# A change to a kernel

A Trainium2 kernel in raw Bass. Each change is traced through the code before it is run; then its result is given, and at the end why.

## The inputs

From the reference program:

~~~python
D_MODEL = 1024
BATCH = 1
SEQ = 512
DEPTH = 1
DEC_BATCH = 8
DEC_SEQ = 4
PAST_LEN = 4096
PAGE_SIZE = 128
MLSTM_WIDTH = D_MODEL // 2
MLSTM_HEADS = 4
MLSTM_DK = MLSTM_WIDTH // MLSTM_HEADS
MLSTM_DV = MLSTM_WIDTH // MLSTM_HEADS
CONV_WIDTH = D_MODEL - MLSTM_WIDTH
CONV_KERNEL = 31
CONV_GROUPS = 8
MIX_WIDTH = MLSTM_WIDTH + CONV_WIDTH
CHUNK = 64
IN_COLS = 4 * MLSTM_WIDTH + 2 * MLSTM_HEADS + 2 * CONV_WIDTH
PEER_HEADS = 8
N_KEYS = 128
N_EXPERTS = N_KEYS * N_KEYS
PEER_TOPK = 16
PEER_KEY_DIM = 256
PEER_HALF = PEER_KEY_DIM // 2
PEER_BLOCK = 256
EPS = 1e-6
kernel_name = 'hymba_mlstm_conformer_peer_step'
_drawn_inputs = setup_inputs
def setup_inputs(seed: int = 0) -> dict:
    key = jax.random.key(seed)
    ks = jax.random.split(key, 24)
    f32 = jnp.float32
    nrm = lambda k, s: jax.random.normal(k, s, dtype=f32)
    x_prompt = nrm(ks[0], (BATCH, SEQ, D_MODEL))
    x_sample = nrm(ks[1], (DEC_BATCH, DEC_SEQ, D_MODEL))
    state_C = 0.1 * nrm(ks[2], (DEPTH, DEC_BATCH, MLSTM_HEADS, MLSTM_DK, MLSTM_DV))
    state_n = 0.5 * nrm(ks[3], (DEPTH, DEC_BATCH, MLSTM_HEADS, MLSTM_DK))
    state_m = nrm(ks[4], (DEPTH, DEC_BATCH, MLSTM_HEADS))
    state_conv = 0.5 * nrm(ks[5], (DEPTH, DEC_BATCH, CONV_KERNEL - 1, CONV_WIDTH))
    norm_mix = 1.0 + 0.02 * nrm(ks[6], (DEPTH, D_MODEL))
    w_in = nrm(ks[7], (DEPTH, D_MODEL, IN_COLS)) * D_MODEL ** -0.5
    b_i = 0.1 * nrm(ks[8], (DEPTH, MLSTM_HEADS))
    b_f = 3.0 + 0.5 * nrm(ks[9], (DEPTH, MLSTM_HEADS))
    b_gates = jnp.concatenate([b_i, b_f], axis=-1)
    w_dw = nrm(ks[10], (DEPTH, CONV_KERNEL, CONV_WIDTH)) * CONV_KERNEL ** -0.5
    b_dw = 0.02 * nrm(ks[11], (DEPTH, CONV_WIDTH))
    gn_gain = 1.0 + 0.02 * nrm(ks[12], (DEPTH, CONV_WIDTH))
    gn_bias = 0.02 * nrm(ks[13], (DEPTH, CONV_WIDTH))
    w_out = nrm(ks[14], (DEPTH, MIX_WIDTH, D_MODEL)) * MIX_WIDTH ** -0.5
    norm_ffn = 1.0 + 0.02 * nrm(ks[15], (DEPTH, D_MODEL))
    w_query = nrm(ks[16], (DEPTH, D_MODEL, PEER_HEADS * PEER_KEY_DIM)) * D_MODEL ** -0.5
    keys1 = nrm(ks[17], (DEPTH, PEER_HEADS, N_KEYS, PEER_HALF)) * PEER_HALF ** -0.5
    keys2 = nrm(ks[18], (DEPTH, PEER_HEADS, N_KEYS, PEER_HALF)) * PEER_HALF ** -0.5
    u_experts = nrm(ks[19], (DEPTH, N_EXPERTS, D_MODEL)) * D_MODEL ** -0.5
    v_experts = 0.1 * nrm(ks[20], (DEPTH, N_EXPERTS, D_MODEL))
    norm_final = 1.0 + 0.02 * nrm(ks[21], (D_MODEL,))
    return {'x_prompt': x_prompt, 'x_sample': x_sample,
            'state_C': state_C, 'state_n': state_n, 'state_m': state_m, 'state_conv': state_conv,
            'norm_mix': norm_mix, 'w_in': w_in, 'b_gates': b_gates, 'w_dw': w_dw, 'b_dw': b_dw,
            'gn_gain': gn_gain, 'gn_bias': gn_bias, 'w_out': w_out, 'norm_ffn': norm_ffn,
            'w_query': w_query, 'keys1': keys1, 'keys2': keys2, 'u_experts': u_experts,
            'v_experts': v_experts, 'norm_final': norm_final}
def setup_inputs(seed=0):
    import zlib
    import numpy as np
    out = dict(_drawn_inputs(seed))
    spreads = {}
    factors = {'b_dw': 3.539, 'gn_gain': 5.921, 'gn_bias': 7.27, 'norm_ffn': 8.0, 'norm_final': 2.741}
    for name, (base, spread) in spreads.items():
        noise = np.random.default_rng([zlib.crc32(name.encode()), seed]).standard_normal(out[name].shape)
        drawn = base * np.exp(spread * noise) if base else spread * noise
        out[name] = __import__('jax').numpy.asarray(drawn.astype(out[name].dtype))
    for name, factor in factors.items():
        out[name] = (out[name] * factor).astype(out[name].dtype)
    return out
~~~

## The kernel

This version passes the check below. Parts that the changes do not touch are left out, as marked.

~~~python
import concourse.bass as bass
from concourse import mybir
from contextlib import ExitStack
D = 1024
KC = D // 128
SEQ, NB, NT = 512, 8, 4
NS = NB * NT
H = 4
CC = 4
TAPS = 31
HIST = TAPS - 1
QC = 16
PH = 8
TOPK = 16
PICKS = PH * TOPK
# ... lines 16 to 18 left out
PAIRS = [(0, 1, 16, 0), (1, 1, 8, 16), (2, 1, 5, 24), (3, 1, 4, 29), (4, 1, 3, 33), (5, 3, 2, 36), (8, 8, 1, 42)]
CAND = 50
HITS = 8
# ... lines 22 to 27 stand in the diff
N_W = N_IN + N_OUT + QC
W_SLOTS = 4
KINDS_IN = [("g", c) if h == 0 else ("a", c) for c in range(CC) for h in range(2)] + \
           [(kind, c) for kind in "kqvo" for c in range(H)]
PAUSE = 18
U_SLOTS, V_SLOTS = 8, 4
N_PICK = [PICKS * NS // 128] + [PICKS] * 4
FIRST_PICK = [sum(N_PICK[:t]) for t in range(5)]
# ... lines 36 to 41 stand in the diff
    jobs = []
    for g, tiles in enumerate(GROUPS):
        jobs += [("xT", t, half) for t in tiles for half in range(2)]
        jobs += [("gate_i", g), ("gate_f", g)]
        jobs += [("in", g, i) for i in range(N_IN)]
# ... lines 47 to 56 stand in the diff
        self.engine, self.sem, self.n = engine, sem, 0
    def __call__(self, ins):
        self.n += 1
# ... lines 60 to 63 left out
def build(nc, a, o):
# ... lines 65 to 67 left out
    J = pp_jobs()
    with ExitStack() as ctx:
# ... lines 70 to 73 left out
        def view(region_, at, **dims):
            n = 1
            for d in dims.values():
                n *= d
            flat = region_[:, at:at + n]
            if len(dims) == 1:
                return flat
            names = " ".join(dims)
            return flat.rearrange(f"p ({names}) -> p {names}", **dims)
        W = sb("w_ring", [128, W_SLOTS, KC, 128])
        x = sb("x_res", [128, 5, D])
        xn = sb("x_normed", [128, 4, D])
        xnT = sb("x_normed_T", [128, KC, GMAX])
# ... lines 87 to 89 left out
        up = sb("u_prompt", [128, CC, HIST + GMAX])
        mixT = sb("mix_T", [128, KC, GMAX])
        region = sb("region", [128, 3 * QC * 128])
        qT = view(region, 0, h=H, n=GMAX)
        kT = view(region, H * GMAX, h=H, n=GMAX)
# ... lines 95 to 101 stand in the diff
        V = [v_ring[:, s * D:(s + 1) * D] for s in range(V_SLOTS)]
        Cs = view(u_ring, 0, h=H, b=NB, e=128)
        us = view(v_ring, 0, c=CC, b=NB, w=HIST + NT)
        vm = [view(v_ring, 1088 + 1024 * i, b=NB, e=128) for i in range(2)]
        BT = view(v_ring, 3136, h=H, n=NS)
        Cp = sb("C_prompt", [128, H, 128])
        keys = sb("keys_T", [128, QC, 128])
# ... lines 109 to 164 left out
        cols = sb("cols", [128, 4, H])
# ... lines 166 to 175 left out
        yps = ctx.enter_context(nc.psum_tensor("y", [128, D], f32))
# ... lines 177 to 182 left out
        w_land = [sem(f"w_land{s}") for s in range(W_SLOTS)]
        consts = sem("consts")
        pp_full, pp_free = sem("pp_full"), [sem(f"pp_free{i}") for i in range(2)]
# ... lines 186 to 188 left out
        mix_c, conv_done, hist_ready = sem("mix_c"), sem("conv_done"), sem("hist_ready")
# ... lines 190 to 195 left out
        sumsq2, xn_ready = sem("sumsq2"), sem("xn_ready")
        spread_x = sem("spread_x")
        scores_read, picked = sem("scores_read"), sem("picked")
# ... lines 199 to 208 left out
        def filled(eng, job):
            eng.wait_ge(pp_full, J[job] + 1)
        def evacuated(eng, job):
            eng.wait_ge(pp_free[J[job] % 2], J[job] // 2 + 1)
        def bank(job):
# ... lines 214 to 224 stand in the diff
            def load_x(t):
                rows = TILES[t][0]
                src = a["x_sample"] if t == 0 else a["x_prompt"][(t - 1) * 128:t * 128, :]
# ... lines 228 to 235 stand in the diff
            sp.dma_start(wg[:, :, :], a["w_gates"]).then_inc(ld_small, 16)
            sp.dma_start(bi[:, :], a["b_gates"][0:H, :]).then_inc(ld_small, 16)
            sp.dma_start(bf[:, :], a["b_gates"][H:2 * H, :]).then_inc(ld_small, 16)
            for n in range(W_SLOTS):
                load_w(n)
            for dst, name in ((wdw[:, :, :], "w_dw"), (bdw[:, :], "b_dw"), (gng[:, :], "gn_gain"),
                              (gnb[:, :], "gn_bias"), (m0[:, :], "state_m"), (nsm[:, :, :], "state_n"),
                              (us[:, :, :, 0:HIST], "conv_hist")):
                sp.dma_start(dst, a[name]).then_inc(ld_small, 16)
            for t in (2, 3, 4):
                load_x(t)
# ... lines 247 to 253 stand in the diff
            sp.wait_ge(cs_added, H)
# ... lines 255 to 264 stand in the diff
            sp.wait_ge(att_done, 5)
            sp.dma_start(o["C_p"], Cp[:, :, :]).then_inc(out_p, 16)
            sp.dma_start(o["n_p"], npr[:, :]).then_inc(out_p, 16)
# ... lines 268 to 274 stand in the diff
                dst = o["y_s"] if t == 0 else o["y_p"][(t - 1) * 128:t * 128, :]
                sp.dma_start(dst, x[0:TILES[t][0], t, :]).then_inc(out_y, 16)
            sp.wait_ge(out_y, 16 * 5)
            sp.wait_ge(out_s, 16 * 4)
            sp.wait_ge(out_p, 16 * 4)
        @block.gpsimd
        def _(pool):
# ... lines 282 to 335 left out
            def gathers(*streams):
# ... lines 337 to 339 left out
                with pool.Fori(0, blocks // 2) as i:
                    for h in range(2):
                        for kind, t, lo, _ in streams:
                            src = idx[:, t % 3, :]
                            pool.tensor_copy(rings[kind][1][:, h, :],
                                             src[:, ds(i * 2 * BLOCK + (lo + h) * BLOCK, BLOCK)]).then_inc(staged, 1)
                        pool.wait_ge(staged, i * 2 * n + (base + (h + 1) * n))
                        for r in range(BLOCK):
                            for kind, t, lo, _ in streams:
                                table, now, ring, slots, land, freed = rings[kind]
                                s = r % slots
                                pool.wait_ge(freed, i * 2 * BLOCK + ((lo + h) * BLOCK + r + FIRST_PICK[t] + 1))
# ... lines 352 to 371 left out
            src = idx[:, 4 % 3, :]
            with pool.Fori(0, N_PICK[4] // 16) as i:
                n_pe, n_dve = 0, 0
                for r in range(16):
                    if r % BLOCK == 0:
                        pool.wait_ge(u_free, i * LAST_DVE + (u_first + U_SLOTS - LAST_DVE // 2 + n_dve))
                        pool.tensor_copy(last_idx[:, r:r + BLOCK], src[:, ds(i * 16 + r, BLOCK)]).then_inc(staged, 1)
                        pool.wait_ge(staged, i * 2 + (turns[0] + r // BLOCK + 1))
# ... lines 380 to 393 left out
        def _(pe):
            def job(name):
                n = J[name]
                if n >= 2:
                    pe.wait_ge(pp_free[n % 2], n // 2)
                return pp[n % 2]
            def transposes(name, src, rows, cols_of, count):
                p = job(name)
                for i in range(count):
                    ins = pe.transpose(p[:, i * 128:i * 128 + rows], cols_of(src, i), ident[0:rows, 0:rows])
                ins.then_inc(pp_full, 1)
# ... lines 405 to 425 stand in the diff
                    rows = TILES[t][0]
                    pe.wait_ge(xs_ready, t + 1)
                    for half in range(2):
                        transposes(("xT", t, half), x4n if t == 4 else xn[0:rows, XN_SLOT[t], :], rows,
                                   lambda s, i, half=half: s[:, (4 * half + i) * 128:(4 * half + i + 1) * 128], 4)
                for t in GROUPS[g]:
                    for half in range(2):
                        evacuated(pe, ("xT", t, half))
                if g == 0:
                    pe.wait_ge(ld_small, 16 * 11)
                for kind, at in (("gate_i", 0), ("gate_f", H)):
                    p = job((kind, g))
                    for k in range(KC):
                        ins = pe.matmul(p[0:H, 0:WIDTH[g]], wg[:, k, at:at + H], xnT[:, k, 0:WIDTH[g]],
                                        start=(k == 0), stop=(k == KC - 1))
                    ins.then_inc(pp_full, 1)
# ... lines 442 to 448 stand in the diff
                for c in range(CC):
                    p = job(("mean", g, c))
                    pe.matmul(p[:, 0:n], halves[:, :], cv[:, c, 0:n], start=True, stop=True).then_inc(pp_full, 1)
                for c in range(CC):
                    pe.wait_ge(squared, CC * g + c + 1)
                    p = job(("var", g, c))
                    pe.matmul(p[:, 0:n], halves[:, :], ct[:, c, 0:n], start=True, stop=True).then_inc(pp_full, 1)
            def attention(t):
                rows, col, g = TILES[t]
                nb = NB if t == 0 else 1
                slot = t - GROUPS[g][0]
                span = slice(col, col + rows)
# ... lines 461 to 497 left out
                ins.then_inc(pp_full, 1)
# ... lines 499 to 508 left out
                if t:
                    for h in range(H):
                        pe.matmul(pC[:, h * 128:(h + 1) * 128], kw[:, h, :], v[:, slot, h, :], start=True, stop=True)
                    for h in range(H):
                        ins = pe.matmul(pS[:, DN + h:DN + h + 1], kw[:, h, :], ones[:, :], start=True, stop=True)
# ... lines 514 to 525 stand in the diff
                    pe.wait_ge(cs_added, h)
                for half in range(2):
                    pe.matmul(yps[:, half * 512:(half + 1) * 512], kwS[:, h, :],
                              vm[h % 2][0:NS, 4 * half:4 * half + 4, :].rearrange("p b e -> p (b e)"),
# ... lines 530 to 559 stand in the diff
                if t:
                    pe.wait_ge(y_ready, t)
                for half in range(2):
                    pe.matmul(yps[0:rows, half * 512:(half + 1) * 512], ident[0:rows, 0:rows],
                              x[0:rows, t, half * 512:(half + 1) * 512], start=True, stop=True, skip_group_check=True)
                first = FIRST_PICK[t]
                turn = LAST_PE if t == 4 else BLOCK
                with pe.Fori(0, pe_picks(t) // turn) as i:
                    for r in range(turn):
                        s = r % V_SLOTS
                        pe.wait_ge(v_land[s], i * (16 * turn // V_SLOTS) + 16 * (first // V_SLOTS + r // V_SLOTS + 1))
                        pe.wait_ge(diag_ready, i * turn + (first + r + 1))
                        for half in range(2):
                            ins = pe.matmul(yps[0:rows, half * 512:(half + 1) * 512], diag[:, s, 0:rows],
                                            V[s][:, half * 512:(half + 1) * 512], start=False, stop=True,
                                            skip_group_check=True)
                        ins.then_inc(v_done, 1)
            pe.wait_ge(consts, N_CONST)
            inputs(0)
            project_inputs(0, range(PAUSE, N_IN))
            evacuated(pe, ("in", 0, N_IN - 1))
            evacuated(pe, ("in", 0, N_IN - 2))
# ... lines 582 to 599 stand in the diff
        def _(act):
            step = Steps(act, s_act)
            A = act.activation
            def norm1(g):
# ... lines 604 to 610 left out
                A(ss[:, 0, lo:hi], ss[:, 0, lo:hi], ACT.Sqrt, bias=eps[:, :], scale=1.0 / D).then_inc(sumsq1, 1)
            def scale_x(g):
                act.wait_ge(rstd1, g + 1)
                for t in GROUPS[g]:
                    rows = TILES[t][0]
                    dst = x4n if t == 4 else xn[0:rows, XN_SLOT[t], :]
                    if t == 4:
                        act.wait_ge(vm_ready, H)
                    A(dst, x[0:rows, t, :], ACT.Copy, scale=rstd[0:rows, 0, t:t + 1]).then_inc(xs_ready, 1)
            def spread_T(name, t, half, gain):
                rows, col, _ = TILES[t]
                job = (name, t, half)
                filled(act, job)
                if gain:
                    for i in range(4):
                        k = 4 * half + i
                        ins = A(xnT[:, k, col:col + rows], bank(job)[:, i * 128:i * 128 + rows], ACT.Copy, scale=gmix[:, k:k + 1])
                else:
                    ins = A(xnT[:, 4 * half:4 * half + 4, col:col + rows],
                            bank(job)[:, :].rearrange("p (i n) -> p i n", i=4)[:, :, 0:rows], ACT.Copy)
# ... lines 631 to 637 stand in the diff
                    for half in range(2):
                        spread_T("xT", t, half, True)
                for at, (kind, bias) in enumerate((("gate_i", bi), ("gate_f", bf))):
# ... lines 641 to 649 stand in the diff
                n = WIDTH[g]
                act.wait_ge(neg_f, g + 1)
                step(A(lf[:, 0:n], lf[:, 0:n], ACT.Exp))
                step.done()
                A(lf[:, 0:n], lf[:, 0:n], ACT.Ln, bias=1.0).then_inc(log_f, 1)
            def input_chunks(g, chunks):
                n = WIDTH[g]
                for i in chunks:
                    kind, c = KINDS_IN[i]
                    if g == 1 and kind == "k" and c == 0:
                        act.wait_ge(scores_read, 2)
# ... lines 661 to 674 left out
                    else:
                        dst, f = (v, ACT.Copy) if kind == "v" else (sigo, ACT.Sigmoid)
# ... lines 677 to 681 left out
                    ins.then_inc(free(job), 1)
            def exp_rows(t):
# ... lines 684 to 687 left out
                A(decR[:, 0:nb], decR[:, 0:nb], ACT.Exp).then_inc(rows_exp, 1)
            def mixer(g):
                n = WIDTH[g]
                for c in range(CC):
                    act.wait_ge(centred, CC * g + c + 1)
                    A(ct[:, c, 0:n], cv[:, c, 0:n], ACT.Square).then_inc(squared, 1)
                for c in range(CC):
                    job = ("var", g, c)
                    filled(act, job)
                    A(ct[:, c, 0:n], bank(job)[:, 0:n], ACT.Sqrt, bias=eps[:, :]).then_inc(free(job), 1)
                for c in range(CC):
                    act.wait_ge(normed, CC * g + c + 1)
                    A(mixT[:, CC + c, 0:n], cv[:, c, 0:n], ACT.Silu, bias=gnb[:, c:c + 1], scale=gng[:, c:c + 1]).then_inc(mix_c, 1)
                for t in GROUPS[g]:
                    rows, col, _ = TILES[t]
                    if t == 0:
                        act.wait_ge(att_b, 1)
                        A(BT, pB[:, 0:H * NS].rearrange("p (h n) -> p h n", h=H), ACT.Copy).then_inc(bt_copied, 1)
                    act.wait_ge(att_e, t + 1)
                    for h in range(H):
                        ins = A(att[0:rows, h, 0:rows], att[0:rows, h, 0:rows], ACT.Exp, bias=cols[0:rows, 0, h:h + 1])
                    ins.then_inc(att_w, 1)
                    if t + 1 in GROUPS[g]:
                        exp_rows(t + 1)
                    job = ("hT", t)
# ... lines 713 to 742 stand in the diff
            def gates(t):
                n = N_PICK[t]
                s = sub[:, t % 2, 0:n]
                act.wait_ge(u_free, U_SLOTS + FIRST_PICK[t] + n)
                step(A(s, s, ACT.Exp))
                A(dots[:, t % 2, 0:n], dots[:, t % 2, 0:n], ACT.Gelu).then_inc(z_act, 1)
            def diagonals(t):
                src = fold if t == 0 else ident
# ... lines 751 to 754 left out
                with act.Fori(0, pe_picks(t) // turn) as i:
                    for r in range(turn):
                        pick = r + r // 3 if t == 4 else r
                        act.wait_ge(v_done, i * turn + (first + r + 1))
                        A(diag[:, r % V_SLOTS, 0:w], src[:, 0:w], ACT.Copy,
                          scale=z[:, t % 2, ds(i * (16 if t == 4 else BLOCK) + pick, 1)]).then_inc(diag_ready, 1)
            def final(t):
# ... lines 762 to 765 left out
                src = acc if t == 4 else yps
                step(A(x[0:rows, t, :], src[0:rows, :], ACT.Square, accum_out=ss[0:rows, 2, t:t + 1]))
                step.done()
# ... lines 769 to 789 stand in the diff
                if t < 4:
                    gates(t + 1)
                final(t)
        @block.vector
        def _(dve):
# ... lines 795 to 797 left out
            def conv(g, pair):
                if g == 0:
                    parts = [(us, slice(0, NS), True), (up, slice(NS, WIDTH[0]), False)]
                else:
                    parts = [(up, slice(0, GMAX), False)]
# ... lines 803 to 820 left out
            def root1(g):
                dve.wait_ge(sumsq1, g + 1)
                lo, hi = GROUPS[g][0], GROUPS[g][-1] + 1
                dve.reciprocal(rstd[:, 0, lo:hi], ss[:, 0, lo:hi]).then_inc(rstd1, 1)
            def mixer_first(g):
# ... lines 826 to 835 left out
                for pair in range(2):
                    two = slice(2 * pair, 2 * pair + 2)
                    last = 4 * pair + 3
# ... lines 839 to 865 left out
            def rows_of(t):
                rows, col, g = TILES[t]
                b, gg, M, gx = (R[:, i, 0:rows] for i in (0, 1, 2, 6))
                span = slice(col, col + rows)
# ... lines 870 to 876 left out
                if sample:
# ... lines 878 to 884 left out
                    last = bt(M)[:, :, NT - 1:NT]
# ... lines 886 to 904 left out
            def attention(t):
                rows, col, g = TILES[t]
# ... lines 907 to 944 left out
                dve.tensor_tensor(den[0:rows, :], den[0:rows, :], pS[0:rows, DA:DA + H], ALU.add).then_inc(den_read, 1)
# ... lines 946 to 972 left out
            def sample_states():
                def masked(h):
                    dve.tensor_tensor(vm[h % 2][0:NS], bc(v[0:NS, 0, h, :], 1, [NS, NB, 128]),
                                      bc(bmask[:, :], 2, [NS, NB, 128]), ALU.mult).then_inc(vm_ready, 1)
                masked(0)
                for h in range(H):
# ... lines 979 to 984 left out
                    step(dve.tensor_tensor(nsm[:, h, :], nsm[:, h, :], dh, ALU.mult))
                    step.done()
                    dve.wait_ge(cs_new, h + 1)
# ... lines 988 to 1004 stand in the diff
                step(dve.reciprocal(rstd[0:rows, 1, t:t + 1], ss[0:rows, 1, t:t + 1]))
                step.done()
                if t == 0:
                    dve.wait_ge(ld_gains, 16)
# ... lines 1009 to 1020 stand in the diff
                    for c in chunks:
                        step(dve.max(topv[:, c, k], s[:, c, :]))
# ... lines 1023 to 1030 left out
                if part == 3 or t == 0:
                    step.done()
                    dve.tensor_copy(topf[:, 0:chunks[-1] + 1], topu[:, 0:chunks[-1] + 1]).then_inc(scores_read, 1)
                    dve.wait_ge(scores_read, t + 1)
            def candidates(t):
# ... lines 1036 to 1040 left out
                for out, src in ((cand, vals), (ceid, first)):
                    for i, ni, nj, at in PAIRS:
                        shape = [128, nh, ni, nj]
                        dst = out[:, 0:nh, at:at + ni * nj]
# ... lines 1045 to 1071 left out
            def experts_of(t, part):
                half = N_PICK[t] // TOPK // 2
# ... lines 1074 to 1084 left out
            def routing(t):
                return ([lambda p=p: top_lists(t, p) for p in range(4 if t else 1)] + [lambda: candidates(t)] +
                        [lambda p=p: experts_of(t, p) for p in range(2)])
            def dot_products(t, lo, hi):
                first = FIRST_PICK[t]
                if t == 0:
                    dve.wait_ge(spread_x, 48)
                    dve.wait_ge(xn_ready, 1)
                with dve.Fori(lo, hi) as i:
                    for r in range(BLOCK):
                        dve.wait_ge(u_land[r], i * 16 + 16 * (first // BLOCK + 1))
                        dve.scalar_tensor_tensor(out=U[r], in0=U[r], scalar=1.0, in1=xn[:, XN_SLOT[t], :],
                                                 op0=ALU.mult, op1=ALU.mult,
                                                 accum_out=dots[:, t % 2, ds(i * BLOCK + r, 1)]).then_inc(u_free, 1)
            def half_block(t, block, half):
                first = FIRST_PICK[t] + block * BLOCK
                for r in range(4 * half, 4 * half + 4):
                    pick = block * BLOCK + r
                    dve.wait_ge(u_land[r], 16 * (first // BLOCK + 1))
                    dve.scalar_tensor_tensor(out=U[r], in0=U[r], scalar=1.0, in1=xn[:, XN_SLOT[t], :],
                                             op0=ALU.mult, op1=ALU.mult,
                                             accum_out=dots[:, t % 2, pick:pick + 1]).then_inc(u_free, 1)
            def gates(t):
                n = N_PICK[t]
                nh = n // TOPK
                s = sub[:, t % 2, 0:n].rearrange("p (h k) -> p h k", k=TOPK)
                zt = z[:, t % 2, 0:n]
                dve.wait_ge(z_act, t + 1)
                if t >= 2:
                    dve.wait_ge(diag_ready, FIRST_PICK[t - 1])
                step(dve.tensor_reduce(zsum[:, 0:nh], s, AX.X, ALU.add))
                step.done()
                step(dve.reciprocal(zsum[:, 0:nh], zsum[:, 0:nh]))
                step.done()
                step(dve.tensor_tensor(zt.rearrange("p (h k) -> p h k", k=TOPK), s, bc(zsum[:, 0:nh], 2, [128, nh, TOPK]), ALU.mult))
                step.done()
                dve.tensor_tensor(zt, zt, dots[:, t % 2, 0:n], ALU.mult).then_inc(z_ready, 1)
            def last_rows():
# ... lines 1123 to 1125 left out
                with dve.Fori(0, N_PICK[4] // 16) as i:
                    for r in range(LAST_DVE):
                        dve.wait_ge(u_land[r], i * 16 + 16 * (land + 1))
                        dve.wait_ge(share, i * LAST_DVE + (r + 1))
                        dve.scalar_tensor_tensor(out=acc, in0=U[r], scalar=z[:, 0, ds(i * 16 + 4 * r + 3, 1)],
                                                 in1=acc, op0=ALU.mult, op1=ALU.add).then_inc(share, 1)
# ... lines 1132 to 1134 left out
                dve.wait_ge(share, 1 + N_PICK[4] * LAST_DVE // 16)
                dve.tensor_tensor(acc, acc, yps[:, :], ALU.add).then_inc(last_sum, 1)
            def final(t):
# ... lines 1138 to 1143 left out
                src = acc if t == 4 else yps
                dve.scalar_tensor_tensor(out=x[0:rows, t, :], in0=src[0:rows, :], scalar=rstd[0:rows, 2, t:t + 1],
                                         in1=gain[0:rows, :], op0=ALU.mult, op1=ALU.mult).then_inc(y_ready, 1)
            dve.wait_ge(consts, N_CONST)
            dve.memset(credit[:, 0:1], 0.0).then_inc(u_free, U_SLOTS)
            dve.memset(credit[:, 1:2], 0.0).then_inc(v_done, V_SLOTS)
            root1(0)
            dve.wait_ge(ld_small, 16 * 11)
            mixer_first(0)
            root1(1)
            dve.tensor_copy(up[:, :, 0:HIST], up[:, :, 128:128 + HIST]).then_inc(hist_ready, 1)
            group_norm(0)
            for t in GROUPS[0]:
# ... lines 1157 to 1192 stand in the diff
            for t in range(2, 5):
                parts = routing(t + 1) if t < 4 else []
                at = 0
                for part, end in zip(parts, (2, 3, 5, 7, 8, 10, 11)):
# ... lines 1197 to 1204 left out
def kernel(x_prompt, x_sample, state_C, state_n, state_m, state_conv, norm_mix, w_in, b_gates, w_dw, b_dw,
# ... lines 1206 to 1214 left out
    part = {"q": wi[:, 0:w], "k": wi[:, w:2 * w], "v": wi[:, 2 * w:3 * w], "o": wi[:, 3 * w:4 * w],
            "a": wi[:, 4 * w + 2 * H:4 * w + 2 * H + w], "g": wi[:, 4 * w + 2 * H + w:]}
    part = {name: chunks(p) for name, p in part.items()}
    w_all = np.concatenate([np.stack([part[kind][c] for kind, c in KINDS_IN]), chunks(w_out[0]), chunks(w_query[0])])
    chan = lambda p: p.reshape(CC, 128).T
    ins = {
        "x_sample": x_sample.reshape(NS, D), "x_prompt": x_prompt[0],
        "w_all": w_all,
        "w_gates": wi[:, 4 * w:4 * w + 2 * H].reshape(KC, 128, 2 * H).transpose(1, 0, 2),
        "b_gates": b_gates[0].reshape(2 * H, 1),
        "gain_mix": norm_mix[0].reshape(KC, 128).T,
# ... lines 1226 to 1237 left out
    ins = {name: np.ascontiguousarray(p) for name, p in ins.items()}
# ... lines 1239 to 1254 left out
~~~

## The check

Each version is built for the chip and then run in the instruction-level simulator with its race detector on. The run must end, and the outputs must be finite and agree with the reference within bounds. A version can fail by a data race, a semaphore race, a deadlock, NaN or inf, wrong values, a read of memory that it has not written, or a refusal by the build. The simulator fills memory that was never written with NaN and refuses most reads of bytes that still belong to an earlier tile.

## Change 1, to the kernel above

~~~diff
--- before.py
+++ after.py
@@ -22,6 +22,9 @@
 TILES = [(NS, 0, 0), (128, NS, 0), (128, 0, 1), (128, 128, 1), (128, 256, 1)]
 GROUPS = [(0, 1), (2, 3, 4)]
 WIDTH = [NS + 128, 384]
+SETS = [(0,), (1,), (2, 3, 4)]
+SET_OF = [0, 1, 2, 2, 2]
+SET_COLS = [slice(0, NS), slice(NS, NS + 128), slice(0, 384)]
 GMAX = 384
 XN_SLOT = [0, 1, 2, 3, 0]
 N_IN, N_OUT = 24, 8
@@ -36,6 +39,13 @@
 BLOCK = 8
 LAST_PE, LAST_DVE = 12, 4
 LEAD = 4
+W_JOBS = []
+for _s, _tiles in enumerate(SETS):
+    if _s != 1:
+        W_JOBS += [(("in", _s // 2, i), i) for i in range(N_IN)]
+    W_JOBS += [(("out", _s, j), N_IN + j) for j in range(N_OUT)]
+    W_JOBS += [(("query", _s, c), N_IN + N_OUT + c) for c in range(QC)]
+W_TURN = {job: n for n, (job, _) in enumerate(W_JOBS)}
 def pe_picks(t):
     return N_PICK[t] * LAST_PE // 16 if t == 4 else N_PICK[t]
 def pp_jobs():
@@ -47,10 +57,11 @@
         jobs += [("mean", g, c) for c in range(CC)] + [("var", g, c) for c in range(CC)]
         for t in tiles:
             jobs += [("kTr", t), ("hT", t)]
-        jobs += [("out", g, j) for j in range(N_OUT)]
-        jobs += [("x2T", t, half) for t in tiles for half in range(2)]
-        for c in range(QC):
-            jobs += [("query", g, c), ("score", g, c)]
+        for s in (0, 1) if g == 0 else (2,):
+            jobs += [("out", s, j) for j in range(N_OUT)]
+            jobs += [("x2T", t, half) for t in SETS[s] for half in range(2)]
+            for c in range(QC):
+                jobs += [("query", s, c), ("score", s, c)]
     return {name: n for n, name in enumerate(jobs)}
 class Steps:
     def __init__(self, engine, sem):
@@ -95,7 +106,8 @@
         cv = view(region, 2 * H * GMAX, c=CC, n=GMAX)
         ct = view(region, 3 * H * GMAX, c=CC, n=GMAX)
         score = view(region, 0, t=3, c=QC, k=128)
-        qry = mixT[:, 0:2, :]
+        scoreS = view(region, 3 * H * GMAX, c=QC // 4, k=128)
+        qry = [mixT[:, 0:2, 2 * 128:2 * 128 + NS], mixT[:, 0:2, 0:128], mixT[:, 0:2, :]]
         u_ring = sb("u_ring", [128, U_SLOTS * D])
         v_ring = sb("v_ring", [128, V_SLOTS * D])
         U = [u_ring[:, s * D:(s + 1) * D] for s in range(U_SLOTS)]
@@ -214,11 +226,6 @@
             return pp[J[job] % 2]
         def free(job):
             return pp_free[J[job] % 2]
-        def weight_job(n):
-            g, i = divmod(n, N_W)
-            if i < N_IN:
-                return "in", g, i
-            return ("out", g, i - N_IN) if i < N_IN + N_OUT else ("query", g, i - N_IN - N_OUT)
         block = ctx.enter_context(nc.Block())
         @block.sync
         def _(sp):
@@ -228,8 +235,8 @@
                 sp.dma_start(x[0:rows, t, :], src).then_inc(ld_x[t], 16)
             def load_w(n):
                 if n >= W_SLOTS:
-                    sp.wait_ge(pp_full, J[weight_job(n - W_SLOTS)] + 1)
-                sp.dma_start(W[:, n % W_SLOTS, :, :], a["w_all"][n % N_W]).then_inc(w_land[n % W_SLOTS], 16)
+                    sp.wait_ge(pp_full, J[W_JOBS[n - W_SLOTS][0]] + 1)
+                sp.dma_start(W[:, n % W_SLOTS, :, :], a["w_all"][W_JOBS[n][1]]).then_inc(w_land[n % W_SLOTS], 16)
             load_x(0)
             load_x(1)
             sp.dma_start(gmix[:, :], a["gain_mix"]).then_inc(ld_small, 16)
@@ -247,7 +254,13 @@
             sp.dma_start(Cs, a["state_C"]).then_inc(ld_state, 16)
             sp.dma_start(keys[:, :, :], a["keys_T"]).then_inc(ld_keys, 16)
             sp.dma_start(gain[:, :], a["norm_ffn"].broadcast_to([128, D])).then_inc(ld_gains, 16)
-            for n in range(W_SLOTS, N_W):
+            spread, states, late = W_TURN["query", 0, 4], W_TURN["out", 1, 1], W_TURN["query", 2, 4]
+            for n in range(W_SLOTS, spread):
+                load_w(n)
+            sp.wait_ge(xn_ready, 1)
+            for s in range(1, 4):
+                sp.dma_start(xn[NS * s:NS * (s + 1), 0, :], xn[0:NS, 0, :]).then_inc(spread_x, 16)
+            for n in range(spread, states):
                 load_w(n)
             sp.wait_ge(u_ready, 2)
             sp.dma_start(o["conv_s"], us[:, :, :, NT:NT + HIST]).then_inc(out_s, 16)
@@ -255,10 +268,7 @@
             sp.dma_start(o["C_s"], Cs).then_inc(out_s, 16)
             sp.dma_start(o["n_s"], nsm[:, :, :]).then_inc(out_s, 16)
             sp.dma_start(o["m_s"], m0[:, :]).then_inc(out_s, 16)
-            sp.wait_ge(xn_ready, 1)
-            for s in range(1, 4):
-                sp.dma_start(xn[NS * s:NS * (s + 1), 0, :], xn[0:NS, 0, :]).then_inc(spread_x, 16)
-            for n in range(N_W, 2 * N_W - QC + W_SLOTS):
+            for n in range(states, late):
                 load_w(n)
             sp.wait_ge(u_ready, 4)
             sp.dma_start(o["conv_p"], up[:, :, GMAX:GMAX + HIST]).then_inc(out_p, 16)
@@ -268,7 +278,7 @@
             sp.dma_start(o["m_p"], mprev[:, :]).then_inc(out_p, 16)
             sp.wait_ge(xn_ready, 5)
             sp.dma_start(gain[:, :], a["norm_final"].broadcast_to([128, D])).then_inc(ld_gains, 16)
-            for n in range(2 * N_W - QC + W_SLOTS, 2 * N_W):
+            for n in range(late, len(W_JOBS)):
                 load_w(n)
             for t in range(5):
                 sp.wait_ge(y_ready, t + 1)
@@ -405,21 +415,19 @@
             def weights(n):
                 pe.wait_ge(w_land[n % W_SLOTS], 16 * (n // W_SLOTS + 1))
                 return W[:, n % W_SLOTS, :, :]
-            def project(name, g, n, actT, rows_out):
-                w = weights(n)
+            def project(name, tiles, cols, actT, rows_out):
+                w = weights(W_TURN[name])
                 p = job(name)
                 if rows_out:
-                    parts = [(i, TILES[t][0], TILES[t][1]) for i, t in enumerate(GROUPS[g])]
-                else:
-                    parts = [(0, 128, 0)]
-                for i, rows, col in parts:
-                    for k in range(KC):
-                        if rows_out:
+                    for i, t in enumerate(tiles):
+                        rows, col, _ = TILES[t]
+                        for k in range(KC):
                             ins = pe.matmul(p[0:rows, i * 128:(i + 1) * 128], actT[:, k, col:col + rows], w[:, k, :],
                                             start=(k == 0), stop=(k == KC - 1))
-                        else:
-                            ins = pe.matmul(p[:, 0:WIDTH[g]], w[:, k, :], actT[:, k, 0:WIDTH[g]],
-                                            start=(k == 0), stop=(k == KC - 1))
+                else:
+                    for k in range(KC):
+                        ins = pe.matmul(p[:, 0:cols.stop - cols.start], w[:, k, :], actT[:, k, cols],
+                                        start=(k == 0), stop=(k == KC - 1))
                 ins.then_inc(pp_full, 1)
             def inputs(g):
                 for t in GROUPS[g]:
@@ -442,7 +450,7 @@
                 project_inputs(g, range(PAUSE))
             def project_inputs(g, chunks):
                 for i in chunks:
-                    project(("in", g, i), g, g * N_W + i, xnT, KINDS_IN[i][0] in "ov")
+                    project(("in", g, i), GROUPS[g], slice(0, WIDTH[g]), xnT, KINDS_IN[i][0] in "ov")
             def conv_stats(g):
                 n = WIDTH[g]
                 pe.wait_ge(conv_done, g + 1)
@@ -514,12 +522,12 @@
                     ins.then_inc(att_c, 1)
                 pe.wait_ge(hs_ready, t + 1)
                 transposes(("hT", t), num, rows, lambda s, h, rows=rows: s[0:rows, h, :], H)
-            def outputs(g):
-                pe.wait_ge(mix_c, CC * (g + 1))
-                for t in GROUPS[g]:
+            def outputs(s):
+                pe.wait_ge(mix_c, CC * (s // 2 + 1))
+                for t in SETS[s]:
                     evacuated(pe, ("hT", t))
                 for j in range(N_OUT):
-                    project(("out", g, j), g, g * N_W + N_IN + j, mixT, True)
+                    project(("out", s, j), SETS[s], None, mixT, True)
             def sample_states(h):
                 pe.wait_ge(vm_ready, h + 1)
                 if h:
@@ -530,30 +538,29 @@
                               start=True, stop=True)
                 pe.matmul(pS[:, DN + h * NB:DN + (h + 1) * NB], kwS[:, h, :], bmask[:, :],
                           start=True, stop=True).then_inc(cs_new, 1)
-            def queries(g):
-                for t in GROUPS[g]:
+            def queries(s):
+                for t in SETS[s]:
                     rows = TILES[t][0]
                     pe.wait_ge(xn_ready, t + 1)
                     for half in range(2):
-                        transposes(("x2T", t, half), xn, rows,
-                                   lambda s, i, t=t, half=half, rows=rows:
-                                   s[0:rows, XN_SLOT[t], (4 * half + i) * 128:(4 * half + i + 1) * 128], 4)
-                for t in GROUPS[g]:
+                        transposes(("x2T", t, half), xn[0:rows, XN_SLOT[t], :], rows,
+                                   lambda s, i, half=half: s[:, (4 * half + i) * 128:(4 * half + i + 1) * 128], 4)
+                for t in SETS[s]:
                     for half in range(2):
                         evacuated(pe, ("x2T", t, half))
-                if g == 0:
+                if s == 0:
                     pe.wait_ge(ld_keys, 16)
                 for c in range(QC):
-                    project(("query", g, c), g, g * N_W + N_IN + N_OUT + c, xnT, False)
-                    p = job(("score", g, c))
-                    evacuated(pe, ("query", g, c))
-                    for i, t in enumerate(GROUPS[g]):
-                        rows, col, _ = TILES[t]
+                    project(("query", s, c), None, SET_COLS[s], xnT, False)
+                    p = job(("score", s, c))
+                    evacuated(pe, ("query", s, c))
+                    for i, t in enumerate(SETS[s]):
+                        rows = TILES[t][0]
                         low = c // 4 * NS if t == 0 else 0
-                        ins = pe.matmul(p[low:low + rows, i * 128:(i + 1) * 128], qry[:, c % 2, col:col + rows], keys[:, c, :],
-                                        start=True, stop=True)
+                        ins = pe.matmul(p[low:low + rows, i * 128:(i + 1) * 128], qry[s][:, c % 2, i * 128:i * 128 + rows],
+                                        keys[:, c, :], start=True, stop=True)
                     ins.then_inc(pp_full, 1)
-                    if g == 0 and 2 <= c < 2 + 2 * H and c % 2 == 0:
+                    if s == 0 and 2 <= c < 2 + 2 * H and c % 2 == 0:
                         sample_states(c // 2 - 1)
             def experts(t):
                 rows, _, g = TILES[t]
@@ -582,18 +589,19 @@
             conv_stats(0)
             attention(0)
             attention(1)
-            outputs(0)
-            queries(0)
+            for s in (0, 1):
+                outputs(s)
+                queries(s)
+            experts(0)
             inputs(1)
-            experts(0)
             project_inputs(1, range(PAUSE, N_IN))
             evacuated(pe, ("in", 1, N_IN - 1))
             evacuated(pe, ("in", 1, N_IN - 2))
             conv_stats(1)
             for t in GROUPS[1]:
                 attention(t)
-            outputs(1)
-            queries(1)
+            outputs(2)
+            queries(2)
             for t in range(1, 5):
                 experts(t)
         @block.scalar
@@ -631,7 +639,6 @@
                 ins.then_inc(free(job), 1)
             def inputs(g):
                 n = WIDTH[g]
-                scale_x(g)
                 if g == 0:
                     act.wait_ge(ld_small, 16 * 11)
                 for t in GROUPS[g]:
@@ -641,9 +648,9 @@
                     job = (kind, g)
                     filled(act, job)
                     A(rowsIF[:, at, 0:n], bank(job)[0:H, 0:n], ACT.Identity, bias=bias[:, :]).then_inc(free(job), 1)
-                if g == 0:
-                    log_rows(0)
+                log_rows(g)
                 if g == 1:
+                    act.wait_ge(scores_read, 1)
                     act.wait_ge(hist_ready, 1)
                 input_chunks(g, range(PAUSE))
             def log_rows(g):
@@ -713,30 +720,33 @@
                     filled(act, job)
                     A(mixT[:, 0:H, col:col + rows], bank(job)[:, :].rearrange("p (h n) -> p h n", h=H)[:, :, 0:rows],
                       ACT.Copy).then_inc(free(job), 1)
-                for t in GROUPS[g]:
+            def norm2(s):
+                for t in SETS[s]:
                     rows = TILES[t][0]
-                    evacuated(act, ("out", g, N_OUT - 1))
-                    evacuated(act, ("out", g, N_OUT - 2))
+                    evacuated(act, ("out", s, N_OUT - 1))
+                    evacuated(act, ("out", s, N_OUT - 2))
                     if t == 4:
                         act.wait_ge(u_free, U_SLOTS + N_PICK[0])
                     step(A(xn[0:rows, XN_SLOT[t], :], x[0:rows, t, :], ACT.Square, accum_out=ss[0:rows, 1, t:t + 1]))
                     step.done()
                     A(ss[0:rows, 1, t:t + 1], ss[0:rows, 1, t:t + 1], ACT.Sqrt, bias=eps[0:rows, :], scale=1.0 / D).then_inc(sumsq2, 1)
-            def queries(g):
-                n = WIDTH[g]
-                for t in GROUPS[g]:
+            def queries(s):
+                cols = SET_COLS[s]
+                n = cols.stop - cols.start
+                for t in SETS[s]:
                     for half in range(2):
                         spread_T("x2T", t, half, False)
                 for c in range(QC):
-                    job = ("query", g, c)
+                    job = ("query", s, c)
                     filled(act, job)
-                    A(qry[:, c % 2, 0:n], bank(job)[:, 0:n], ACT.Copy).then_inc(free(job), 1)
-                    job = ("score", g, c)
+                    A(qry[s][:, c % 2, 0:n], bank(job)[:, 0:n], ACT.Copy).then_inc(free(job), 1)
+                    job = ("score", s, c)
                     filled(act, job)
-                    if g == 0:
+                    if s == 0:
                         part = slice(c // 4 * NS, (c // 4 + 1) * NS)
-                        step(A(score[part, 0, c % 4, :], bank(job)[part, 0:128], ACT.Copy))
-                        ins = A(score[:, 1, c, :], bank(job)[:, 128:256], ACT.Copy)
+                        ins = A(scoreS[part, c % 4, :], bank(job)[part, 0:128], ACT.Copy)
+                    elif s == 1:
+                        ins = A(score[:, 0, c, :], bank(job)[:, 0:128], ACT.Copy)
                     else:
                         ins = A(score[:, 0:3, c, :], bank(job)[:, 0:384].rearrange("p (t k) -> p t k", t=3), ACT.Copy)
                     ins.then_inc(free(job), 1)
@@ -769,21 +779,26 @@
                 A(ss[0:rows, 2, t:t + 1], ss[0:rows, 2, t:t + 1], ACT.Sqrt, bias=eps[0:rows, :], scale=1.0 / D).then_inc(sumsq3, 1)
             act.wait_ge(consts, N_CONST)
             norm1(0)
+            scale_x(0)
             inputs(0)
             exp_rows(0)
             input_chunks(0, range(PAUSE, N_IN))
+            mixer(0)
+            norm2(0)
             norm1(1)
-            mixer(0)
             queries(0)
-            inputs(1)
+            norm2(1)
+            scale_x(1)
+            queries(1)
             gates(0)
-            log_rows(1)
             diagonals(0)
             final(0)
+            inputs(1)
             exp_rows(2)
             input_chunks(1, range(PAUSE, N_IN))
             mixer(1)
-            queries(1)
+            norm2(2)
+            queries(2)
             gates(1)
             for t in range(1, 5):
                 diagonals(t)
@@ -988,17 +1003,17 @@
                     step(dve.tensor_tensor(nsm[:, h, :], nsm[:, h, :], pS[:, DN + h * NB:DN + (h + 1) * NB], ALU.add))
                     dve.tensor_tensor(Cs[:, h, :, :].rearrange("p b e -> p (b e)"),
                                       Cs[:, h, :, :].rearrange("p b e -> p (b e)"), yps[:, :], ALU.add).then_inc(cs_added, 1)
-            def residual(g, j):
-                job = ("out", g, j)
+            def residual(s, j):
+                job = ("out", s, j)
                 filled(dve, job)
                 span = slice(j * 128, (j + 1) * 128)
-                if g == 0:
-                    step(dve.tensor_tensor(x[0:NS, 0, span], x[0:NS, 0, span], bank(job)[0:NS, 0:128], ALU.add))
-                    ins = dve.tensor_tensor(x[:, 1, span], x[:, 1, span], bank(job)[:, 128:256], ALU.add)
+                if s == 0:
+                    dst, src = x[0:NS, 0, span], bank(job)[0:NS, 0:128]
+                elif s == 1:
+                    dst, src = x[:, 1, span], bank(job)[:, 0:128]
                 else:
-                    ins = dve.tensor_tensor(x[:, 2:5, span], x[:, 2:5, span],
-                                            bank(job)[:, 0:384].rearrange("p (t e) -> p t e", t=3), ALU.add)
-                ins.then_inc(free(job), 1)
+                    dst, src = x[:, 2:5, span], bank(job)[:, 0:384].rearrange("p (t e) -> p t e", t=3)
+                dve.tensor_tensor(dst, dst, src, ALU.add).then_inc(free(job), 1)
             def norm2(t):
                 rows = TILES[t][0]
                 dve.wait_ge(sumsq2, t + 1)
@@ -1009,12 +1024,11 @@
                 dve.scalar_tensor_tensor(out=xn[0:rows, XN_SLOT[t], :], in0=x[0:rows, t, :], scalar=rstd[0:rows, 1, t:t + 1],
                                          in1=gain[0:rows, :], op0=ALU.mult, op1=ALU.mult).then_inc(xn_ready, 1)
             def top_lists(t, part):
-                g = TILES[t][2]
-                s = score[:, t - GROUPS[g][0]]
+                s = scoreS if t == 0 else score[:, 0 if t == 1 else t - 2]
                 chunks = range(4 * part, 4 * part + 4)
                 last = chunks[-1] if t else QC - 1
-                evacuated(dve, ("score", g, last))
-                evacuated(dve, ("score", g, last - 1))
+                evacuated(dve, ("score", SET_OF[t], last))
+                evacuated(dve, ("score", SET_OF[t], last - 1))
                 topu = topi.bitcast(u32)
                 for half in range(2):
                     k = slice(8 * half, 8 * half + 8)
@@ -1157,36 +1171,44 @@
                 attention(t)
             for j in range(N_OUT):
                 residual(0, j)
-            for t in GROUPS[0]:
-                norm2(t)
+            norm2(0)
+            root1(1)
             sample_states()
-            for part in routing(0):
-                part()
+            parts = routing(0)
+            for j in range(N_OUT):
+                if j % 2 == 0:
+                    parts[j // 2]()
+                residual(1, j)
+            norm2(1)
             lists, rest = routing(1)[0:4], routing(1)[4:]
-            for part in lists:
-                part()
-            dot_products(0, 0, N_PICK[0] // BLOCK)
+            dot_products(0, 0, 2)
+            lists[0]()
+            dot_products(0, 2, 3)
+            lists[1]()
+            dot_products(0, 3, 4)
+            lists[2]()
+            lists[3]()
+            gates(0)
             for part in rest:
                 part()
-            gates(0)
+            dot_products(1, 0, 3)
             mixer_first(1)
-            dot_products(1, 0, 1)
             group_norm(1)
             for i, t in enumerate(GROUPS[1]):
                 attention(t)
-                dot_products(1, i + 1, i + 2)
+                dot_products(1, i + 3, i + 4)
             for j in range(N_OUT):
-                residual(1, j)
-                half_block(1, 4 + j // 2, j % 2)
+                residual(2, j)
+                half_block(1, 6 + j // 2, j % 2)
             for t in GROUPS[1]:
                 norm2(t)
             final(0)
             lists, rest = routing(2)[0:4], routing(2)[4:]
-            dot_products(1, 8, 11)
+            dot_products(1, 10, 13)
             lists[0]()
-            dot_products(1, 11, 14)
+            dot_products(1, 13, 15)
             lists[1]()
-            dot_products(1, 14, 16)
+            dot_products(1, 15, 16)
             gates(1)
             for part in lists[2:] + rest:
                 part()
~~~

### Trace

1. Hunks in order.
 - SETS, SET_OF, SET_COLS: tile sets (0), (1), (2,3,4).
 - W_JOBS and W_TURN: weight order.
 - `pp_jobs`: "out", "x2T", "query" and "score" per set, on the two `pp` banks.
 - `scoreS` in `region`; `qry` becomes a list of `mixT` views.
 - SP: `load_w` by W_JOBS; `spread_x` and the state stores move.
 - PE: `project`, `outputs`, `queries` per set; `experts(0)` before `inputs(1)`.
 - ACT: `scale_x` and `log_rows` re-placed, wait on `scores_read` added, `norm2` split from `mixer`, main order changed, with `norm1(1)` moved behind `mixer(0)` and `norm2(0)`.
 - DVE: `residual`, `top_lists` per set; main order changed from line 1157 on, with a `root1(1)` added after `norm2(0)`.

2. Weight order. Set 0 gives 24 + 8 + 16 = 48 turns, set 1 gives 24 (48 to 71), set 2 gives 48 (72 to 119): 120 in all. `spread` = 36, `states` = 49, `late` = 72 + 24 + 8 + 4 = 108. PE consumes in 0, out 0, query 0, out 1, query 1, in 1, out 2, query 2, which is the same order. Slot 36 % 4 = 0 waits for `pp_full` of turn 32, and `w_land[0]` reaches 16 * 10 for turn 36. The order agrees.

3. Can SP block on `xn_ready` 1 before turn 36? Turns up to 35 are issued, so out 0 (24 to 31) and query chunks 0 to 3 are covered, and `norm2(0)` on DVE needs only out 0. At 49 the wait `cs_added, H` needs `sample_states(3)` at c = 8, turn 40, already loaded. No cycle here.

4. `scoreS` occupies floats 4608 to 5120 of `region`, the start of `ct`. Its ACT writes follow `mixer(0)`, where ACT waited on `normed`. The next input chunks come behind `act.wait_ge(scores_read, 1)`, and `top_lists(0)` increments that after `step.done()`. The ACT destinations at lines 661 to 674 are left out; the added wait covers them in any case. `score` slot 0 spans 0 to 2048, over `qT` and `kT`, whose second-group rewrite waits for `scores_read` 2.

5. `qry` for set 0 uses `mixT` columns 256 to 287, outside columns 0 to 159 used by tiles 0 and 1. For set 1 it uses columns 0 to 127 of chunks 0 and 1, while out 1 reads `mixT[:, k, 32:160]`. ACT writes `qry[1]` only after x2T of tile 1, hence after `xn_ready` 2, hence after all of out 1 was evacuated. Closed by `evacuated(act, ("out", s, N_OUT - 1))`.

6. Dot products of tile 1: blocks 0–2, then 3, 4, 5, then half blocks 6 to 9, then 10–12, 13–14, 15. That is 16 blocks, each once. Tile 0: 0–1, 2, 3, which is 4 blocks = 32 picks. `routing(0)` has 1 + 1 + 2 = 4 parts, taken at j = 0, 2, 4, 6. The counts agree. The gather order of Pool (lines 352 to 371) is left out.

7. Moved `norm1(1)` on ACT. Old order: `norm1(0)`, `inputs(0)`, `exp_rows(0)`, `input_chunks(0, ...)`, `norm1(1)`, `mixer(0)`. New order: `input_chunks(0, ...)`, `mixer(0)`, `norm2(0)`, `norm1(1)`, `queries(0)`. Its last line increments `sumsq1`: `...ACT.Sqrt, bias=eps[:, :], scale=1.0 / D).then_inc(sumsq1, 1)`. Who waits for the value 2? `root1(1)` on DVE: `dve.wait_ge(sumsq1, g + 1)`.

8. Where does DVE call `root1(1)`? The diff adds it after `norm2(0)`. But the unchanged main program has, ahead of the last hunk:
 `mixer_first(0)`, `root1(1)`, `dve.tensor_copy(up[:, :, 0:HIST], ...)`, `group_norm(0)`, `for t in GROUPS[0]:`.
 Is that first `root1(1)` removed? The last hunk starts at old line 1157 with `attention(t)`, and the loop header above it is line 1156. The offset to the new file is +14 at the end of the hunk at 1009 (1009 + 12 to 1024 + 11) and +14 at 1157 to 1171. Nothing between them changes, so the early call remains and there are two.

9. DVE run by hand. After `norm1(0)`, `sumsq1` = 1. `root1(0)` passes, `mixer_first(0)` runs, and the early `root1(1)` waits for `sumsq1` >= 2. DVE's stream stops there; `group_norm(0)`, `attention(0)`, `attention(1)` and `residual(0, j)` are all behind it.

10. ACT run by hand. After the first inputs ACT enters `mixer(0)`. It waits for `centred`, then `normed`, then `att_e`. The bodies of `mixer_first` and `group_norm` are partly left out, so the exact wait where ACT stops is not fixed. Could ACT still reach `norm1(1)`? It would have to pass `norm2(0)`, which does `evacuated(act, ("out", s, N_OUT - 1))`. That `pp_free` increment comes only from `residual(0, 7)` on DVE, through `.then_inc(free(job), 1)`, and `residual(0, j)` is printed after the blocked `root1(1)`.

11. Could another increment raise `sumsq1` to 2? The printed increment is that of `norm1`, and the only calls are `norm1(0)` and `norm1(1)`. Lines 604 to 610 are left out, but a second increment per call would let the old wait of `root1(1)` pass after `norm1(0)` alone, which defeats its purpose. So the cycle stands: DVE waits for ACT's `norm1(1)`, ACT waits for DVE's `residual(0, 7)`. PE cannot break it, since it supplies neither increment.

12. Remaining places. `log_rows(1)` inside `inputs(1)` needs `neg_f` 2 from DVE, whose producing line is left out. `experts(0)` overwrites `yps` with no direct wait on `cs_added`, but out 1 needed `residual(1, j)` frees issued behind `sample_states()` on the strict-FIFO Vector queue the Trainium skill describes. Neither is reached.

13. Weighing. The weight, region and pick counts hold. The leftover `root1(1)` ahead of `group_norm(0)` forms a cycle on every schedule, early in the program and before any output depends on the new buffers. The forecast is a deadlock: DVE at `sumsq1` >= 2, ACT inside `mixer(0)` or `norm2(0)`, the other engines starving behind them.

Verdict before the run: it deadlocks (chance of passing: 3 in 100).

### Result

The version deadlocked.

~~~text
DeadlockException: Deadlock detected!
simulate(): machine quiescent with 28 timeline(s) still parked — deadlock:
  core 0 I-124: parked on SemWait { wait: SyncWait { sync_type: semaphore, id: 114, ant_name: Some("pp_full"), wait_mode: sem_ge_imm, wait_value: Some(43), wait_reg: None }, receive_overhead_ns: 0 }
  core 0 I-2427: parked on SemWait { wait: SyncWait { sync_type: semaphore, id: 115, ant_name: Some("pp_free0"), wait_mode: sem_ge_imm, wait_value: Some(16), wait_reg: None }, receive_overhead_ns: 29 }
  core 0 I-401: parked on SemWait { wait: SyncWait { sync_type: semaphore, id: 172, ant_name: Some("out_s"), wait_mode: sem_ge_imm, wait_value: Some(64), wait_reg: None }, receive_overhead_ns: 8 }
  core 0 I-4778: parked on SemWait { wait: SyncWait { sync_type: semaphore, id: 123, ant_name: Some("centred"), wait_mode: sem_ge_imm, wait_value: Some(1), wait_reg: None }, receive_overhead_ns: 8 }
[cut]
~~~

## Trying a fix

Steps 7 to 11 found this fault. ACT's park at `centred` >= 1 is the first wait of `mixer(0)`; SP's `pp_full` >= 43 is `("out", 0, 0)`, and PE's `pp_free0` >= 16 is `("mean", 0, 2)`. The message is cut before any `sumsq1` line. `norm1(1)` must precede `mixer(0)`, with one `root1(1)`.

~~~diff
--- before.py
+++ after.py
@@ -784,7 +784,7 @@
             exp_rows(0)
             input_chunks(0, range(PAUSE, N_IN))
+            norm1(1)
             mixer(0)
             norm2(0)
-            norm1(1)
             queries(0)
             norm2(1)
@@ -1173,5 +1173,4 @@
                 residual(0, j)
             norm2(0)
-            root1(1)
             sample_states()
             parts = routing(0)
~~~

`norm1(1)` raises `sumsq1` to 2 before ACT enters `mixer(0)`, so the early `root1(1)` passes and `group_norm(0)` follows. Its left-out scratch writes return to the point that the passing version used, before `norm2(0)` touches `xn`. One `root1(1)` leaves `rstd1` at 2 without a rewrite beside `scale_x(1)`. The risk is a second fault hidden later: the left-out gather order of Pool, the place of `x4n`, or the producer of `neg_f`. Passing is somewhat likelier than not. Chance of passing: 57 in 100.

The patched version passed the check.

The run confirms that ordering `sumsq1` this way ends the deadlock; the patched version was not run on a chip. The patch cures the cycle but gives up the later place of `norm1(1)` and `root1(1)`. The try's "must precede `mixer(0)`" holds only while the early `root1(1)` stays: deleting that call instead is another place to mend. Its remark on scratch writes before `norm2(0)` guesses at left-out lines.

## Why change 1 failed

A wait never ends when its increment sits behind another wait that only a later instruction of the blocked engine can satisfy, directly or through other engines. The rule comes from the code: each engine runs its stream in order. Before the change the early `root1(1)` was safe because ACT issued `norm1(1)` ahead of `mixer(0)`. A chip would hang too; no chip run was made.

The trace in hindsight. The forecast was right, and steps 7 to 11 decided it. The counts of 120 turns, `late` = 108 and 16 blocks hold, and so does the +14 offset by which step 8 found two calls.

Step 10 left open where ACT stops. The message settles it inside `mixer(0)`, so step 13's alternative of `norm2(0)` drops out. Step 11 rested on the left-out body of `norm1`, though one increment per call agrees with both runs.

Steps 4, 6 and 12 touched left-out lines. They claimed no second fault, and none showed: the patched version keeps the region, pick order and `yps` arrangement that they examined.

To carry over. When a producer call moves later on one engine, look in the unchanged lines for every consumer call on the other engines, even where the diff adds a later one, and walk the streams to see whether a consumer now waits ahead of what the producer needs.
